# A change to a kernel

A Trainium2 kernel in Tile. Each change is traced through the code before it is run; then its result is given, and at the end why.

## The inputs

From the reference program:

~~~python
D_MODEL = 1024
BATCH = 1
SEQ = 256
DEPTH = 1
GRID_W = 64
DA_HEADS = 4
DA_HEAD_DIM = 64
DA_V_DIM = 2 * DA_HEAD_DIM
DA_WIDTH = DA_HEADS * DA_V_DIM
Q_BLOCK = 128
ROPE_THETA = 10000.0
NA_HEADS = 8
NA_HEAD_DIM = 64
NA_WIDTH = NA_HEADS * NA_HEAD_DIM
NA_KH_MAX = 8
NA_KW = 16
N_BRANCHES = 2
IN_COLS = 3 * DA_WIDTH + 3 * NA_WIDTH + N_BRANCHES * D_MODEL
IN_SPLITS = (DA_WIDTH, 2 * DA_WIDTH, 3 * DA_WIDTH,
             3 * DA_WIDTH + NA_WIDTH, 3 * DA_WIDTH + 2 * NA_WIDTH,
             3 * DA_WIDTH + 3 * NA_WIDTH)
N_EXPERTS = 32
TOP_K = 4
D_EXPERT = 1024
SWIGLU_ALPHA = 1.702
SWIGLU_LIMIT = 7.0
MOE_BLOCK = 256
LN_EPS = 1e-5
RMS_EPS = 1e-5
DEEPNORM_ALPHA = (2 * DEPTH) ** 0.25
DEEPNORM_BETA = (8 * DEPTH) ** -0.25
kernel_name = "hybrid_diffattn_natten_moe_deepnorm"
_drawn_inputs = setup_inputs
def setup_inputs(seed: int = 0) -> dict:
    key = jax.random.key(seed)
    ks = jax.random.split(key, 24)
    L = DEPTH
    f32 = jnp.float32
    def nrm(k, shape, s):
        return jax.random.normal(k, shape, f32) * s
    col_scale = jnp.concatenate([
        jnp.ones((2 * DA_WIDTH,), f32), jnp.full((DA_WIDTH,), DEEPNORM_BETA, f32),
        jnp.ones((2 * NA_WIDTH,), f32), jnp.full((NA_WIDTH,), DEEPNORM_BETA, f32),
        jnp.ones((N_BRANCHES * D_MODEL,), f32)])
    return {
        "x": nrm(ks[0], (BATCH, SEQ, D_MODEL), 1.0),
        "w_in": nrm(ks[1], (L, D_MODEL, IN_COLS), D_MODEL ** -0.5) * col_scale,
        "b_in": nrm(ks[2], (L, IN_COLS), 0.02),
        "lambda_q1": nrm(ks[3], (L, DA_HEAD_DIM), 0.1),
        "lambda_k1": nrm(ks[4], (L, DA_HEAD_DIM), 0.1),
        "lambda_q2": nrm(ks[5], (L, DA_HEAD_DIM), 0.1),
        "lambda_k2": nrm(ks[6], (L, DA_HEAD_DIM), 0.1),
        "subln_g": 1.0 + nrm(ks[7], (L, DA_V_DIM), 0.02),
        "rpb": nrm(ks[8], (L, NA_HEADS, 2 * NA_KH_MAX - 1, 2 * NA_KW - 1), 0.02),
        "w_branch_da": nrm(ks[9], (L, DA_WIDTH, D_MODEL), DA_WIDTH ** -0.5),
        "w_branch_na": nrm(ks[10], (L, NA_WIDTH, D_MODEL), NA_WIDTH ** -0.5),
        "w_out": nrm(ks[11], (L, D_MODEL, D_MODEL), D_MODEL ** -0.5) * DEEPNORM_BETA,
        "ln1_g": 1.0 + nrm(ks[12], (L, D_MODEL), 0.02),
        "ln1_b": nrm(ks[13], (L, D_MODEL), 0.02),
        "w_router": nrm(ks[14], (L, D_MODEL, N_EXPERTS), D_MODEL ** -0.5),
        "b_router": nrm(ks[15], (L, N_EXPERTS), 0.01),
        "w_mlp1": nrm(ks[16], (L, N_EXPERTS, D_MODEL, 2 * D_EXPERT), D_MODEL ** -0.5),
        "b_mlp1": nrm(ks[17], (L, N_EXPERTS, 2 * D_EXPERT), 0.02),
        "w_mlp2": nrm(ks[18], (L, N_EXPERTS, D_EXPERT, D_MODEL), D_EXPERT ** -0.5) * DEEPNORM_BETA,
        "b_mlp2": nrm(ks[19], (L, N_EXPERTS, D_MODEL), 0.02),
        "ln2_g": 1.0 + nrm(ks[20], (L, D_MODEL), 0.02),
        "ln2_b": nrm(ks[21], (L, D_MODEL), 0.02),
    }
def setup_inputs(seed=0):
    import zlib
    import numpy as np
    out = dict(_drawn_inputs(seed))
    spreads = {}
    factors = {'lambda_q1': 4.462,
     'lambda_k1': 3.372,
     'lambda_q2': 47.733,
     'subln_g': 4.156,
     'rpb': 48.772,
     'b_router': 3.014,
     'b_mlp1': 8.0,
     'b_mlp2': 6.504,
     'ln2_g': 8.718,
     'ln2_b': 8.107}
    for name, (base, spread) in spreads.items():
        noise = np.random.default_rng([zlib.crc32(name.encode()), seed]).standard_normal(out[name].shape)
        drawn = base * np.exp(spread * noise) if base else spread * noise
        out[name] = __import__('jax').numpy.asarray(drawn.astype(out[name].dtype))
    for name, factor in factors.items():
        out[name] = (out[name] * factor).astype(out[name].dtype)
    return out
~~~

## The kernel

This version passes the check below. Parts that the changes do not touch are left out, as marked.

~~~python
import math
from contextlib import ExitStack
import concourse.bass as bass
import concourse.tile as tile
from concourse import mybir
from concourse._compat import with_exitstack
from concourse.masks import make_identity
F32 = mybir.dt.float32
F32R = mybir.dt.float32r
I32 = mybir.dt.int32
AF = mybir.ActivationFunctionType
ALU = mybir.AluOpType
AX = mybir.AxisListType
T = 256
D = 1024
NE = 32
CAP = 64
RING = 5
SPL = 2
ALPHA = 2.0 ** 0.25
LN_EPS = 1e-5
LAM_INIT = 0.8 - 0.6 * math.exp(-0.3 * 0)
LIMIT = 7.0
SIG = 1.702
NEG = -1.0e30
@with_exitstack
def block_kernel(ctx: ExitStack, tc: tile.TileContext, x, xT, w_in, cols_in, b_v, lam_v,
                 rpbx, w_da, w_na, w_out, ln1_g, ln1_b, w_router, b_router,
                 w1, b1, w2, b2, ln2_g, ln2_b, consts, out):
    nc = tc.nc
    keep = ctx.enter_context(tc.tile_pool(name="keep", bufs=1))
    ringp = ctx.enter_context(tc.tile_pool(name="ring", bufs=RING))
    splp = ctx.enter_context(tc.tile_pool(name="spl", bufs=SPL))
    big = ctx.enter_context(tc.tile_pool(name="big", bufs=1))
    pp = ctx.enter_context(tc.tile_pool(name="pp", bufs=1, space=bass.MemoryType.PSUM))
    def act(o, i, f=AF.Copy, **kw):
        return nc.scalar.activation(o, i, f, **kw)
    def tt(o, a, b, op):
        return nc.vector.tensor_tensor(out=o, in0=a, in1=b, op=op)
    def bc(src, parts=128):
        n = src.shape[-1]
        return bass.AP(tensor=src.tensor, offset=src.offset, ap=[[0, parts], [1, n]])
    chunks = []
    for g in range(10):
        for s in range(2):
            chunks.append((w_in[s * 512:(s + 1) * 512, g * 512:(g + 1) * 512]
                           .rearrange("(k p) c -> p k c", p=128), 4))
    for half in range(2):
        for w in (w_da, w_na):
            chunks.append((w[:, half * 512:(half + 1) * 512].rearrange("(k p) c -> p k c", p=128), 4))
    for s in range(4):
        chunks.append((w_out[s * 256:(s + 1) * 256, :].rearrange("(k p) c -> p k c", p=128), 2))
    N1 = len(chunks)
    def m1c(e, u):
        return w1[e, u * 256:(u + 1) * 256, :].rearrange("(p r) c -> p r c", p=128)
    def m2c(e, u):
        return w2[e, u * 512:(u + 1) * 512, :].rearrange("(p k) c -> p k c", p=128)
    seq = []
    for e in range(NE + 1):
        if e < NE:
            seq += [("m1", e, c) for c in range(8)]
        if e:
            seq += [("m2", e - 1, c) for c in range(4)]
    queue = list(range((N1 + len(seq)) // 2))
    ring = {}
    home = {}
    def spl_tile():
        return splp.tile([128, 4096], F32, name="ring2", tag="sp")
    def ring_tile():
        return ringp.tile([128, 4096], F32, name="ring")
    def feed(where=ring_tile):
        if not queue:
            return
        u = queue.pop(0)
        t = where()
        home[u] = where
        for s in range(2):
            ring[2 * u + s] = t[:, s * 2048:(s + 1) * 2048]
        if 2 * u < N1:
            for i in (2 * u, 2 * u + 1):
                src, k = chunks[i]
                v = ring[i].rearrange("p (k c) -> p k c", k=k)
                if i == 0:
                    for j in range(4):
                        nc.sync.dma_start(v[:, j], src[:, j])
                        load_x(j)
                elif i < 3:
                    for j in range(2):
                        nc.sync.dma_start(v[:, 2 * j:2 * j + 2], src[:, 2 * j:2 * j + 2])
                else:
                    nc.sync.dma_start(v, src)
            return
        kind, e, c = expert_unit(u)
        if kind == "m1":
            nc.sync.dma_start(t.rearrange("p (r c) -> p r c", r=2), m1c(e, c // 2))
        else:
            v, src = t.rearrange("p (k c) -> p k c", k=4), m2c(e, c // 2)
            n = 2 if e == NE - 1 else 4
            for k in range(0, 4, n):
                nc.sync.dma_start(v[:, k:k + n], src[:, k:k + n])
    def expert_unit(u):
        return seq[2 * u - N1]
    half = [None]
    lnt = []
    def feed_half(s):
        if s == 0:
            half[0] = queue.pop(0) if queue else None
        u = half[0]
        if u is None:
            return
        home[u] = "half"
        kind, e, c = expert_unit(u)
        t = ring[2 * u + s] = big.tile([128, 2048], F32, name="ring5", tag=("nh", "xl")[s])
        if kind == "m1":
            nc.sync.dma_start(t, m1c(e, c // 2)[:, s])
        else:
            nc.sync.dma_start(t.rearrange("p (k c) -> p k c", k=2), m2c(e, c // 2)[:, 2 * s:2 * s + 2])
    def refill(i):
        where = home[i // 2]
        if where == "half":
            feed_half(i % 2)
        elif i % 2:
            if not queue and where is not ring_tile and not lnt:
                load_ln2(where())
            else:
                feed(where)
    parts = {}
    def split_tile():
        t = splp.tile([128, 2, 2, 1024], F32R, name="sp", tag="sp")
        return [[t[:, u, n] for n in range(2)] for u in range(2)]
    def split(i):
        if i < N1 and (i, 0) not in parts:
            t = split_tile()
            for u in range(2):
                s = ring[i][:, u * 1024:(u + 1) * 1024]
                ws = t[u]
                act(ws[0], s)
                tt(ws[1], s, ws[0].bitcast(F32), ALU.subtract)
                k = chunks[i][1] // 2
                parts[i, u] = [w.rearrange("p (k c) -> p k c", k=k) for w in ws]
    def wsplit(i):
        k = chunks[i][1] // 2
        p = [parts.pop((i, u)) for u in range(2)]
        return [lambda r, cols=slice(None), n=n: p[r // k][n][:, r % k, cols] for n in range(2)]
    ident = keep.tile([128, 128], F32, name="ident")
    lstrict = keep.tile([128, 128], F32, name="lstrict")
    ones = keep.tile([128, 128], F32, name="ones")
    eps = keep.tile([128, 1], F32, name="eps")
    warm = keep.tile([128, 1], F32, name="warm")
    maskM = keep.tile([128, 2, NE], F32, name="maskM")
    gates = keep.tile([128, 2, NE], F32, name="gates")
    posm = keep.tile([128, 2, NE], F32, name="posm")
    most = keep.tile([1, 1], I32, name="most")
    wr = keep.tile([128, 8, NE], F32, name="wr")
    br = keep.tile([1, 2, NE], F32, name="br")
    gbx = keep.tile([128, 2, 8], F32, name="gbx")
    make_identity(nc, ident)
    nc.vector.memset(ones, 1.0)
    nc.vector.memset(eps, LN_EPS)
    act(warm, eps, AF.Exp)
    nc.gpsimd.affine_select(out=lstrict, in_=ones, compare_op=ALU.is_gt, fill=0.0, base=0,
                            pattern=[[1, 128]], channel_multiplier=-1)
    def preload(f, after):
        act(warm[0:1], after, f, scale=0.0, bias=eps[0:1])
    after = {}
    def at(key, f, *a):
        after.setdefault(key, []).append((f, a))
    def run_after(key):
        for f, a in after.pop(key, ()):
            f(*a)
    p1_scope = ctx.enter_context(ExitStack())
    p1 = p1_scope.enter_context(tc.tile_pool(name="p1", bufs=1))
    xTt = big.tile([128, 8, T], F32, name="xTt", tag="an")
    col = keep.tile([128, 57], F32, name="col")
    binT, gcol, g1col, b1col = col[:, 0:40], col[:, 40:41], col[:, 41:49], col[:, 49:57]
    cst = p1.tile([128, 2 * T + 64], F32, name="cst")
    cs = cst[:, 0:2 * T].rearrange("p (a t) -> p a t", a=2)
    msk = cst[:, 2 * T:]
    lamt = p1.tile([128, 4, 64], F32, name="lamt")
    def load_x(q):
        nc.sync.dma_start(xTt[:, 2 * q:2 * q + 2],
                          xT[256 * q:256 * q + 256, :].rearrange("(k p) t -> p k t", p=128))
    p = pp.tile([128, 512], F32, name="tp", bufs=1)
    for j in range(10):
        nc.tensor.matmul(p[:, 0:128], lhsT=ones, rhs=ones, start=True, stop=True)
    bv = [p1.tile([128, 1, 512], F32, name="bv", tag="nb", bufs=3) for j in range(2)]
    for i in range(RING):
# ... lines 188 to 195 left out
    XH = big.tile([128, 8, T], F32R, name="XH", tag="xh")
    XL = big.tile([128, 8, T], F32R, name="XL", tag="xl")
# ... lines 198 to 207 left out
    nlam = p1.tile([128, 1], F32, name="nlam")
    lt = p1.tile([128, 2, 64], F32, name="lt")
    ls = p1.tile([128, 2], F32, name="ls")
    def neg_lam():
        tt(lt[:, 0], lamt[:, 0], lamt[:, 1], ALU.mult)
        tt(lt[:, 1], lamt[:, 2], lamt[:, 3], ALU.mult)
        nc.vector.tensor_reduce(out=ls, in_=lt, axis=AX.X, op=ALU.add)
        act(ls, ls, AF.Exp)
        tt(nlam, ls[:, 1:2], ls[:, 0:1], ALU.subtract)
        nc.vector.tensor_scalar(nlam, nlam, -LAM_INIT, None, op0=ALU.add)
        nc.vector.tensor_scalar(gcol, gcol, 1.0 - LAM_INIT, None, op0=ALU.mult)
    qq = big.tile([128, 2, 8, T], F32, name="qq", tag="qq")
    qk_da, qk_na = qq[:, 0], qq[:, 1]
    vv = big.tile([128, 2, 2, 512], F32, name="vv", tag="v")
    vt = [vv[:, j] for j in range(2)]
    pj = {}
    def proj_t(i):
        g, s = divmod(i, 2)
        wh, wl = wsplit(i)
        if s == 0:
            pj[g] = pp.tile([128, 4, T], F32, name="pj", bufs=2)
        for k in range(4):
            kk = s * 4 + k
            for c in range(4):
                cc = slice(c * 128, (c + 1) * 128)
                for j, (a, b) in enumerate(((wh, XH), (wl, XH), (wh, XL))):
                    nc.tensor.matmul(pj[g][:, c], lhsT=a(k, cc), rhs=b[:, kk],
                                     start=(kk == 0 and j == 0 and c % 2 == 0),
                                     stop=(kk == 7 and j == 2), skip_group_check=True)
    def proj_v(i):
        g, s = divmod(i, 2)
        wh, wl = wsplit(i)
        if s == 0:
            pj[g] = pp.tile([128, 2, 512], F32, name="pj", bufs=2)
        for k in range(4):
            kk = s * 4 + k
            for h in range(2):
                hh = slice(h * 128, (h + 1) * 128)
                for j, (a, b) in enumerate(((XH, wh), (XH, wl), (XL, wh))):
                    nc.tensor.matmul(pj[g][:, h], lhsT=a[:, kk, hh], rhs=b(k),
                                     start=(kk == 0 and j == 0), stop=(kk == 7 and j == 2),
                                     skip_group_check=True)
    def evac_t(g, dst, f=AF.Identity):
        for c in range(4):
            act(dst[:, c], pj[g][:, c], f, bias=binT[:, 4 * g + c:4 * g + c + 1])
    def rope(dst, g):
        cb = cs[:, 0:1].to_broadcast([128, 2, T])
        for u in range(2):
            qb = p1.tile([128, 2, T], F32, name="qb", tag="pr", bufs=2)
# ... lines 257 to 259 left out
            tm = p1.tile([128, 2, T], F32, name="tm", tag="w", bufs=2)
            for r in range(4):
                a, b = 32 * r, 32 * (r ^ 1)
                tt(tm[b:b + 32], qb[a:a + 32], cs[a:a + 32, 1:2].to_broadcast([32, 2, T]), ALU.mult)
            d = dst[:, 2 * u:2 * u + 2]
            tt(d, qb, cb, ALU.mult)
            tt(d, d, tm, ALU.add)
    def evac_v(g, j):
        tt(vt[j], pj[g], bv[j].to_broadcast([128, 2, 512]), ALU.add)
    SC, W, WT = {}, {}, {}
    aTsq = big.tile([128, 2, 4, T], F32, name="aTsq", tag="nh")
    aT, sq = aTsq[:, 0], aTsq[:, 1]
    PV = {}
    def da_scores(h):
        for c in range(2):
            SC[h, c] = pp.tile([128, 2, T], F32, name="sc", bufs=2)
        for q in range(2):
            for c in range(2):
                cc = slice(c * 64, (c + 1) * 64)
                nc.tensor.matmul(SC[h, c][:, q], lhsT=qk_da[cc, h, q * 128:(q + 1) * 128],
                                 rhs=qk_da[cc, 4 + h, :], start=True, stop=True)
    def da_softmax(h):
        pr = {}
        sms = {}
        for c in range(2):
            sc = SC.pop((h, c))
            sm = sms[c] = p1.tile([128, 4, 2], F32, name="sm", bufs=4)
            nc.vector.tensor_reduce(out=sm[:, 0], in_=sc, axis=AX.X, op=ALU.max)
            nc.vector.tensor_scalar(sm[:, 1], sm[:, 0], -0.125, None, op0=ALU.mult)
            pr[c] = p1.tile([128, 2, T], F32, name="pr", bufs=2)
# ... lines 290 to 293 left out
        W[h] = p1.tile([128, 2, T], F32, name="w", bufs=2)
# ... lines 295 to 299 left out
    def w_transpose(key):
        w = W.pop(key)
        tp = pp.tile([128, 2, T], F32, name="tp", bufs=1)
        for q in range(2):
            for k in range(2):
                nc.tensor.transpose(tp[:, k, q * 128:(q + 1) * 128], w[:, q, k * 128:(k + 1) * 128], ident)
        WT[key] = p1.tile([128, 2, T], F32, name="wt", bufs=2)
        act(WT[key], tp)
    def da_pv(h):
        wt = WT.pop(h)
        pv = pp.tile([128, T], F32, name="pv", bufs=1)
        for k in range(2):
            nc.tensor.matmul(pv, lhsT=vt[0][:, k, h * 128:(h + 1) * 128], rhs=wt[:, k],
                             start=(k == 0), stop=(k == 1))
        act(aT[:, h], pv)
        act(sq[:, h], aT[:, h], AF.Square)
    AA = big.tile([128, 2, 4, T], F32R, name="AA", tag="an")
    AH, AL = AA[:, 0], AA[:, 1]
    def da_norm(u):
        hh = slice(2 * u, 2 * u + 2)
        ms = pp.tile([128, 2, T], F32, name="tp", bufs=1)
        nc.tensor.matmul(ms, lhsT=ones, rhs=sq[:, hh], start=True, stop=True)
        rs = p1.tile([128, 2, T], F32, name="tm", tag="w", bufs=2)
        act(rs, ms, AF.Sqrt, scale=1.0 / 128.0, bias=eps)
        nc.vector.reciprocal(out=rs, in_=rs)
        nc.vector.scalar_tensor_tensor(out=rs, in0=aT[:, hh], scalar=gcol, in1=rs,
                                       op0=ALU.mult, op1=ALU.mult)
        act(AH[:, hh], rs)
        tt(AL[:, hh], rs, AH[:, hh].bitcast(F32), ALU.subtract)
    NB = {}
    def na_bias(h):
        NB[h] = p1.tile([128, 2, T], F32, name="nb", bufs=3)
        nc.sync.dma_start(NB[h], rpbx[h].rearrange("(q p) k -> p q k", p=128))
        v = NB[h].rearrange("p q (r c) -> p (q r) c", c=64)
        nc.gpsimd.tensor_tensor(out=v, in0=v, in1=msk[:, None, :].to_broadcast([128, 8, 64]), op=ALU.add)
    def na_scores(p):
        for s in range(2):
            SC["n", 2 * p + s] = pp.tile([128, 2, T], F32, name="sc", bufs=2)
        for q in range(2):
            for s in range(2):
                rr = slice(s * 64, s * 64 + 64)
                nc.tensor.matmul(SC["n", 2 * p + s][:, q], lhsT=qk_na[rr, p, q * 128:(q + 1) * 128],
                                 rhs=qk_na[rr, 4 + p, :], start=True, stop=True)
    def na_softmax(h):
        sc = SC.pop(("n", h))
        nb = NB.pop(h)
        s = p1.tile([128, 2, T], F32, name="pr", bufs=2)
        nc.vector.scalar_tensor_tensor(out=s, in0=sc, scalar=0.125, in1=nb, op0=ALU.mult, op1=ALU.add)
        sm = p1.tile([128, 4, 2], F32, name="sm", bufs=4)
        nc.vector.tensor_reduce(out=sm[:, 0], in_=s, axis=AX.X, op=ALU.max)
        nc.vector.tensor_scalar(sm[:, 1], sm[:, 0], -1.0, None, op0=ALU.mult)
        w = p1.tile([128, 2, T], F32, name="w", bufs=2)
# ... lines 352 to 357 left out
    NN = []
    def na_alloc():
        n = big.tile([128, 2, 4, T], F32R, name="NN", tag="nh")
        NN.extend((n[:, 0], n[:, 1]))
    def na_pv(p):
        wt = [WT.pop(("n", 2 * p + s)) for s in range(2)]
        pv = pp.tile([128, T], F32, name="pv", bufs=1)
        for k in range(2):
            for s in range(2):
                h = 2 * p + s
                nc.tensor.matmul(pv[s * 64:s * 64 + 64], lhsT=vt[1][:, k, h * 64:(h + 1) * 64], rhs=wt[s][:, k],
                                 start=(k == 0), stop=(k == 1), skip_group_check=True)
        act(NN[0][:, p], pv)
        tt(NN[1][:, p], pv, NN[0][:, p].bitcast(F32), ALU.subtract)
    G = {}
    YB = {}
    MT = {}
    def gate_alloc(n):
        G[n] = qq[:, "ab".index(n)]
    def gate(n, g, half, f):
        evac_t(g, G[n][:, 4 * half:4 * half + 4], f)
    def branch(i):
        half, n = divmod(i - 20, 2)
        wh, wl = wsplit(i)
        h_, l_ = ((AH, AL), NN)[n]
        y = pp.tile([128, 4, T], F32, name="pj", bufs=2)
        YB[half, n] = y
        for c in range(4):
            cc = slice(c * 128, (c + 1) * 128)
            for k in range(4):
                for j, (a, b) in enumerate(((wh, h_), (wl, h_), (wh, l_))):
                    nc.tensor.matmul(y[:, c], lhsT=a(k, cc), rhs=b[:, k],
                                     start=(k == 0 and j == 0 and c % 2 == 0),
                                     stop=(k == 3 and j == 2), skip_group_check=True)
    def gate_a(half):
        y = YB[half, 0]
        for u in range(2):
            g = slice(4 * half + 2 * u, 4 * half + 2 * u + 2)
            tt(G["a"][:, g], G["a"][:, g], y[:, 2 * u:2 * u + 2], ALU.mult)
    def merge(half):
        y = YB[half, 1]
        if half == 0:
            MT["h"] = big.tile([128, 8, T], F32R, name="MH", tag="xh")
            MT["l"] = big.tile([128, 8, T], F32R, name="ML", tag="xl")
        gb = G["b"]
        for u in range(2):
            g = slice(4 * half + 2 * u, 4 * half + 2 * u + 2)
            tt(gb[:, g], gb[:, g], y[:, 2 * u:2 * u + 2], ALU.mult)
            tt(gb[:, g], gb[:, g], G["a"][:, g], ALU.add)
            act(MT["h"][:, g], gb[:, g])
            tt(MT["l"][:, g], gb[:, g], MT["h"][:, g].bitcast(F32), ALU.subtract)
    OUT = {}
    def outproj(steps):
        ws = {s: wsplit(24 + s) for s in steps}
        if 0 in steps:
            for t in range(2):
                for h in range(2):
                    nm = ("sc", "sc", "tp", "pv")[2 * t + h]
                    OUT[t, h] = pp.tile([128, 512], F32, name=nm, bufs=2 if nm == "sc" else 1)
        for t in range(2):
            tk = slice(t * 128, (t + 1) * 128)
            for h in range(2):
                hs = slice(h * 512, (h + 1) * 512)
                for s in steps:
                    wh, wl = ws[s]
                    for k in range(2):
                        kk = 2 * s + k
                        for j, (a, b) in enumerate(((MT["h"], wh), (MT["h"], wl), (MT["l"], wh))):
                            nc.tensor.matmul(OUT[t, h], lhsT=a[:, kk, tk], rhs=b(k, hs),
                                             start=(kk == 0 and j == 0), stop=(kk == 7 and j == 2),
                                             skip_group_check=True)
    late = {}
    def late_loads():
        late["x"] = big.tile([128, 2, D], F32, name="xres", tag="an")
        nc.sync.dma_start(late["x"], x.rearrange("(q p) d -> p q d", p=128))
    def router_loads():
        nc.sync.dma_start(wr, w_router.rearrange("(k p) e -> p k e", p=128))
        nc.sync.dma_start(br[:, 0], b_router.rearrange("(o e) -> o e", o=1))
        for j, src in enumerate((ln1_g, ln1_b)):
            nc.gpsimd.dma_start(gbx[:, j].rearrange("p (c r) -> p c r", r=2), src.rearrange("(c p r) -> p c r", p=128, r=2))
    def router_fold():
        p = pp.tile([128, 512], F32, name="tp", bufs=1)
        for k in range(8):
            nc.tensor.matmul(p[0:1, 0:NE], lhsT=b1col[:, k:k + 1], rhs=wr[:, k], start=(k == 0), stop=(k == 7))
        tt(br[:, 1], br[:, 0], p[0:1, 0:NE], ALU.add)
        tt(wr, wr, g1col.rearrange("p (k o) -> p k o", o=1).to_broadcast([128, 8, NE]), ALU.mult)
    at(2, rope, qk_da[:, 0:4], 0)
    at(5, neg_lam)
# ... lines 446 to 457 left out
    at(12, na_alloc)
    for p, i in enumerate((12, 13, 15, 16)):
        for h in (2 * p, 2 * p + 1):
            at(i - 2, na_bias, h)
# ... lines 462 to 481 left out
    for i in range(N1):
        if i + 1 < N1:
            split(i + 1)
        if i < 20:
# ... lines 486 to 492 left out
        refill(i)
        if i == N1 - 1:
            feed_half(1)
            for j in range(SPL):
                feed(spl_tile)
        run_after(i)
        if i == 18:
            p1_scope.close()
            p2 = ctx.enter_context(tc.tile_pool(name="p2", bufs=1))
            p2b = ctx.enter_context(tc.tile_pool(name="p2b", bufs=1))
            last = ctx.enter_context(tc.tile_pool(name="last", bufs=1))
            feed(lambda: last.tile([128, 4096], F32, name="ring4"))
        if i == 23:
            feed_half(0)
            feed(lambda: big.tile([128, 4096], F32, name="ring3", tag="qq"))
    slot = p2.tile([128, CAP], F32, name="slot")
    slotp = p2.tile([128, 1], F32, name="slotp")
    stack = p2.tile([128, NE], F32R, name="stack")
    for j in range(2):
        nc.gpsimd.iota(slotp[j * CAP:(j + 1) * CAP], pattern=[[0, 1]], base=1, channel_multiplier=1,
                       allow_small_or_imprecise_dtypes=True)
    for j in range(3):
        nc.vector.tensor_copy(stack[j * NE:(j + 1) * NE], ident[:NE, :NE])
    nc.gpsimd.iota(slot, pattern=[[1, CAP]], base=1, channel_multiplier=0,
                   allow_small_or_imprecise_dtypes=True)
    order = ctx.enter_context(ExitStack())
    order.enter_context(tc.manual_schedule())
    xn = late["x"]
    st = [keep.tile([128, 2, 6], F32, name="bnst", bufs=2) for t in range(2)]
    mv = [keep.tile([128, 4], F32, name="bnmv", bufs=2) for t in range(2)]
    def cut(h):
        return slice(h * 512, (h + 1) * 512)
    def residual(t, h):
        v = xn[:, t, cut(h)]
        nc.vector.scalar_tensor_tensor(out=v, in0=v, scalar=ALPHA, in1=OUT[t, h], op0=ALU.mult, op1=ALU.add)
        nc.vector.bn_stats(out=st[t][:, h, :], in_=v)
    def normal(t):
        m = mv[t]
        nc.vector.bn_aggr(out=m[:, 0:2], in_=st[t])
        act(m[:, 2:3], m[:, 1:2], AF.Sqrt, bias=eps)
        nc.vector.reciprocal(out=m[:, 3:4], in_=m[:, 2:3])
        for h in range(2):
            v = xn[:, t, cut(h)]
            nc.vector.tensor_scalar(v, v, m[:, 0:1], m[:, 3:4], op0=ALU.subtract, op1=ALU.mult)
    x1T = big.tile([128, 8, T], F32, name="x1T", tag="xh")
    lgs = {}
    def turn(t):
        pt = [pp.tile([128, 4, 128], F32, name="sc", bufs=2) for u in range(2)]
        for u in range(2):
            for k in range(4):
                nc.tensor.transpose(pt[u][:, k], xn[:, t, (4 * u + k) * 128:(4 * u + k + 1) * 128], ident)
            act(x1T[:, 4 * u:4 * u + 4, t * 128:(t + 1) * 128], pt[u])
    def logits(t):
        pl = lgs[t] = pp.tile([128, 512], F32, name=("tp", "pv")[t], bufs=1)
        for k in range(8):
            nc.tensor.matmul(pl[:, 0:NE], lhsT=x1T[:, k, t * 128:(t + 1) * 128], rhs=wr[:, k], start=(k == 0), stop=False)
        nc.tensor.matmul(pl[:, 0:NE], lhsT=ones[0:1], rhs=br[:, 1], start=False, stop=True)
    m8s = {}
    def choose(t):
        pl = lgs[t][:, 0:NE]
        m8 = m8s[t] = keep.tile([128, 8], F32, name="m8", bufs=2)
        nc.vector.max(out=m8, in_=pl)
        lr = keep.tile([128, NE], F32, name="lr", bufs=2)
        top = keep.tile([128, 8], F32, name="top", bufs=2)
        nc.vector.memset(top[:, 4:8], -3.0e38)
        nc.vector.tensor_copy(top[:, 0:4], m8[:, 0:4])
        nc.vector.match_replace(out=lr, in_to_replace=top, in_values=pl, imm_value=-3.4e38)
        tt(maskM[:, t], lr, pl, ALU.not_equal)
    def keep_logits(t):
        lg = keep.tile([128, NE], F32, name="lg", bufs=2)
        nm = keep.tile([128, 2], F32, name="nm", bufs=2)
        nc.vector.tensor_copy(lg, lgs[t][:, 0:NE])
        nc.vector.tensor_scalar(nm[:, 0:1], m8s[t][:, 0:1], -1.0, None, op0=ALU.mult)
        lgs[t] = lg, nm
    PC = {}
    def count(t):
        PC[t] = pp.tile([128, 512], F32, name="sc", bufs=2)
        if t == 1:
            nc.tensor.matmul(PC[t][:, 0:NE], lhsT=ones, rhs=maskM[:, 0], start=True, stop=False)
        nc.tensor.matmul(PC[t][:, 0:NE], lhsT=lstrict, rhs=maskM[:, t], start=(t == 0), stop=True)
    def place(t):
        nc.vector.scalar_tensor_tensor(out=posm[:, t], in0=PC[t][:, 0:NE], scalar=1.0, in1=maskM[:, t],
                                       op0=ALU.add, op1=ALU.mult)
    def softmax_gates():
        for t in range(2):
            lg, nm = lgs[t]
            ex = keep.tile([128, NE], F32, name="ex", bufs=2)
# ... lines 580 to 582 left out
            nc.vector.reciprocal(out=nm[:, 1:2], in_=nm[:, 1:2])
            nc.vector.tensor_scalar(gates[:, t], ex, nm[:, 1:2], None, op0=ALU.mult)
            if t == 1:
                preload(AF.Sigmoid, ex[0:1, 0:1])
        pn = pp.tile([128, 512], F32, name="pv", bufs=1)
        for t in range(2):
            nc.tensor.matmul(pn[0:1, 0:NE], lhsT=ones[:, 0:1], rhs=maskM[:, t], start=(t == 0), stop=(t == 1))
        cmax = keep.tile([1, 1], F32, name="cmax")
        nc.vector.tensor_reduce(out=cmax, in_=pn[0:1, 0:NE], axis=AX.X, op=ALU.max)
        nc.vector.tensor_copy(most, cmax)
    P, XS, HP, HS, OP, AS, GT, GS = {}, {}, {}, {}, {}, {}, {}, {}
    xs = []
    def gather_alloc(g):
        if not xs:
            xs.append(big.tile([128, 2, 8, 2, CAP], F32, name="XS", tag="xh"))
        P[g] = p2.tile([128, 2, 2, CAP], F32, name="P", tag="P", bufs=1)
        XS[g] = xs[0][:, g % 2]
    def pick(g, ts=slice(0, 2)):
        v = posm[:, ts, 2 * g:2 * g + 2].rearrange("p t (e o) -> p t e o", o=1)
        n = slot.rearrange("p (o u c) -> p o u c", o=1, u=1)
        shape = [128, v.shape[1], 2, CAP]
        return tt(P[g][:, ts], n.to_broadcast(shape), v.to_broadcast(shape), ALU.is_equal)
    def gather(g, k0):
        px = pp.tile([128, 2, 2, CAP], F32, name="pv" if k0 % 4 else "tp", bufs=1)
        for u in range(2):
            k = k0 + u
            for t in range(2):
                v = xn[:, t].rearrange("q (c p r) -> q c r p", p=128, r=2)[:, k // 2, k % 2]
                nc.tensor.matmul(px[:, u], lhsT=v, rhs=P[g][:, t], start=(t == 0), stop=(t == 1))
        for u in range(2):
            k = k0 + u
            act(XS[g][:, k], px[:, u], AF.Identity, scale=gbx[:, 0, k:k + 1], bias=gbx[:, 1, k:k + 1])
    rows = p2.tile([128, 512], F32R, name="rows")
    def token_rows():
        z = p2b.tile([128, 2, 3, NE], F32, name="z", tag="gl", bufs=2)
        hi = z[:, :, 0].bitcast(F32R)
        nc.vector.tensor_copy(hi, gates)
        tt(z[:, :, 1], gates, z[:, :, 0], ALU.subtract)
        nc.vector.tensor_copy(z[:, :, 2], posm)
        nc.vector.memset(rows[0:64, 256:512].bitcast(F32), 0.0)
        nc.vector.memset(rows[64:96, 0:256].bitcast(F32), 0.0)
        return z
    def token_rows_turn(z):
        p = pp.tile([128, 2, 128], F32, name="pv", bufs=1)
        for t in range(2):
            nc.tensor.transpose(p[0:96, t], z[:, t].rearrange("p a e -> p (a e)"), ident)
        v = p.rearrange("p t n -> p (t n)")
        act(rows[0:64, 0:256], v[0:64])
        act(rows[64:96, 256:512], v[64:96])
    def onehot(e):
        p = pp.tile([128, 512], F32, name="pv", bufs=1)
        nc.tensor.matmul(p, lhsT=stack[0:96, e:e + 1].to_broadcast([96, 128]), rhs=rows[0:96], start=True, stop=True)
        GT[e] = p2b.tile([128, 256], F32R, name="GT", bufs=2)
        nc.vector.tensor_scalar(GT[e], p[:, 256:512], slotp[:, 0:1], None, op0=ALU.is_equal)
        GS[e] = keep.tile([128, 1], F32, name="GS", bufs=3)
        w = p2b.tile([128, 4 * CAP], F32, name="as", bufs=2)
        nc.vector.scalar_tensor_tensor(out=w, in0=GT[e].bitcast(F32), scalar=1.0, in1=p[:, 0:256], op0=ALU.mult,
                                       op1=ALU.mult, accum_out=GS[e])
    bT = []
    def bias_load():
        bT.append(big.tile([64, 1024], F32, name="b1r", tag="v"))
        nc.gpsimd.dma_start(bT[0], b1.rearrange("e (h n) -> (e h) n", h=2))
        bT.append(p2.tile([128, 2, 8, NE], F32, name="bT", bufs=1))
    def bias_turn(s):
        v = bT[0].rearrange("r (p j k s) -> r s k j p", j=2, k=2, s=2)
        p = pp.tile([128, 2, 2, NE, 2], F32, name="sc", bufs=2)
        for k in range(2):
            for j in range(2):
                nc.tensor.transpose(p[:, k, j].rearrange("p e h -> p (e h)"), v[:, s, k, j], ident[:64, :64])
        v = p.rearrange("p k j e h -> p (k j) e h")
        for h in range(2):
            act(bT[1][:, h, 4 * s:4 * s + 4], v[:, :, :, h])
    hsas = []
    def m1(i, e, c):
        if c == 0:
            for h in range(2):
                HP[h] = pp.tile([128, 512], F32, name="sc", bufs=2)
        w = ring[i].rearrange("q (h p j n) -> q h j p n", h=2, j=2, n=4)
        for h in range(2):
            for j in range(2):
                nc.tensor.matmul(HP[h][j * CAP:(j + 1) * CAP], lhsT=XS[e // 2][:, c, e % 2], rhs=w[:, h, j],
                                 start=(c == 0), stop=(c == 7), skip_group_check=True)
        refill(i)
        if c == 7:
            if not hsas:
                hsas.append(big.tile([128, 4, 512], F32, name="hsas", tag="v"))
# ... lines 669 to 671 left out
    def activate(e):
        AS[e] = hsas[0][:, 2 + e % 2].rearrange("p (a k c) -> p a k c", a=4, k=2)
        w = []
        for h in range(2):
            v = HS[e][:, h].rearrange("q (p k s) -> q s k p", k=2, s=2)
            nm = "sc" if e else ("tp", "pv")[h]
            p = pp.tile([128, 2, 2, 128], F32, name=nm, bufs=2 if e else 1)
            for s in range(2):
                for k in range(2):
                    nc.tensor.transpose(p[:, s, k], v[:, s, k], ident)
            gl = p2b.tile([128, 2, 4 * CAP], F32, name="gl", bufs=2)
            b = bT[1][:, h, :, e:e + 1].to_broadcast([128, 8, CAP])
            tt(gl.rearrange("p s (k c) -> p (s k) c", c=CAP), p.rearrange("p s k (j c) -> p (s k j) c", c=CAP), b,
               ALU.add)
            g, l = gl[:, 0], gl[:, 1]
            s = p2b.tile([128, 4 * CAP], F32, name="as", bufs=2)
            nc.vector.tensor_scalar(g, g, LIMIT, None, op0=ALU.min)
            act(s, g, AF.Sigmoid, scale=SIG)
            nc.vector.tensor_scalar(l, l, -LIMIT, LIMIT, op0=ALU.max, op1=ALU.min)
            w.append((g, l, s))
# ... lines 692 to 699 left out
    def m2(i, e, c):
        if c == 0:
            OP[e] = pp.tile([128, 512], F32, name="tp", bufs=1)
        for k in range(2):
            for j in range(2):
                n = k * 1024 + j * 512
                nc.tensor.matmul(OP[e][j * CAP:(j + 1) * CAP], lhsT=AS[e][:, c, k], rhs=ring[i][:, n:n + 512],
                                 start=(c + k == 0), stop=(c == 3 and k == 1), skip_group_check=True)
        refill(i)
        if c == 3:
            gate_o(e)
    OHL = {}
    def gate_o(e):
        oh = p2b.tile([128, 512], F32R, name="oh", bufs=1)
        ol = p2b.tile([128, 512], F32R, name="ol", bufs=1)
        act(oh, OP[e], scale=GS[e])
        nc.vector.scalar_tensor_tensor(out=ol, in0=OP[e], scalar=GS[e], in1=oh.bitcast(F32),
                                       op0=ALU.mult, op1=ALU.subtract)
        OHL[e] = oh, ol
    def combine(e):
        for n, w in enumerate(OHL[e]):
            for t in range(2):
                for j in range(2):
                    r = slice(j * CAP, (j + 1) * CAP)
                    nc.tensor.matmul(Y[t][:, j], lhsT=GT[e][r, t * 128:(t + 1) * 128], rhs=w[r], start=(e + n == 0),
                                     stop=False, skip_group_check=True)
    x1p = []
    def x1_load():
        gb = p2b.tile([4, 512], F32, name="gb", tag="oh", bufs=1)
        for j, src in enumerate((ln1_g, ln1_b)):
            nc.gpsimd.dma_start(gb[2 * j:2 * j + 2], src.rearrange("(h n) -> h n", h=2))
        x1p[:] = [gb, p2b.tile([128, 512], F32, name="x1p", tag="ol", bufs=1)]
    def x1_part(t, h, j):
        p = pp.tile([128, 512], F32, name="pv", bufs=1)
        gb, v = x1p
        nc.tensor.matmul(p, lhsT=ident[0:4, 2 * j + h:2 * j + h + 1].to_broadcast([4, 128]), rhs=gb, start=True, stop=True)
        tt(v, v if j else xn[:, t, cut(h)], p, ALU.add if j else ALU.mult)
    def y_x1(t, h):
        nc.tensor.matmul(Y[t][:, h], lhsT=lstrict, rhs=x1p[1], start=False, stop=False, skip_group_check=True)
    yb = []
    def y_bias_load():
        for h in range(2):
            yb.append(p2b.tile([64, 512], F32, name="b2t", tag="gl", bufs=2))
            for j in range(2):
                nc.gpsimd.dma_start(yb[h][j * NE:(j + 1) * NE], b2[:, cut(h)])
    def y_bias(h):
        bh = p2b.tile([64, 512], F32R, name="bh", tag="oh", bufs=1)
        bl = p2b.tile([64, 512], F32R, name="bl", tag="ol", bufs=1)
        act(bh, yb[h])
        tt(bl, yb[h], bh.bitcast(F32), ALU.subtract)
        for t in range(2):
            for w in bh, bl:
                nc.tensor.matmul(Y[t][:, h], lhsT=rows[0:64, t * 128:(t + 1) * 128], rhs=w, start=False, stop=False,
                                 skip_group_check=True)
    def load_ln2(t):
        t = t.rearrange("p (a d) -> p a d", a=4)
        lnt.extend((t[:, 0:2], t[:, 2:4]))
        for j, src in enumerate((ln2_g, ln2_b)):
            nc.gpsimd.dma_start(lnt[0][0:1, j], bc(src, 1))
    def spread_ln2(j, h):
        p = pp.tile([128, 512], F32, name="pv", bufs=1)
        nc.tensor.matmul(p, lhsT=ones[0:1], rhs=lnt[0][0:1, j, cut(h)], start=True, stop=True)
        act(lnt[0][:, j, cut(h)], p)
    def row_stats(h):
        for t in range(2):
            nc.vector.bn_stats(out=st[t][:, h, :], in_=Y[t][:, h])
    for e in range(NE):
        if e:
            at(("m1", e, 2), onehot, e)
            at(("m2", e - 1, 0), activate, e)
        at(("m1", e + 2, 1) if e + 2 < NE else ("m2", e + 1, 1) if e + 1 < NE else ("m2", e, 3), combine, e)
        g = e // 2 + 1
        if g < NE // 2:
            if e % 2 == 0:
                at(("m1", e, 4), gather_alloc, g)
                at(("m1", e, 4), pick, g)
            for k in ((0, 2), (4, 6))[e % 2] if e > 1 else ((0,), (2, 4, 6))[e]:
                at(("m1", e, 5 if e else 7), gather, g, k)
    late_z = []
    def gates_late():
        preload(AF.Exp, mv[1][0:1, 2:3])
        softmax_gates()
        late_z.append(token_rows())
    at(("m1", 0, 2), gates_late)
    at(("m1", 0, 4), lambda: token_rows_turn(late_z[0]))
    at(("m1", 1, 1), lambda: nc.gpsimd.tensor_scalar(lstrict, ident, ALPHA, None, op0=ALU.mult))
    for e in range(4):
        t, h = divmod(e, 2)
        at(("m1", e + 3, 1), x1_load)
        at(("m1", e + 3, 3), x1_part, t, h, 0)
        at(("m1", e + 3, 4), x1_part, t, h, 1)
        at(("m1", e + 3, 6), y_x1, t, h)
    at(("m1", 1, 3), onehot, 0)
    at(("m1", 1, 1), activate, 0)
    at(("m1", 8, 3), y_bias_load)
    at(("m1", 8, 4), y_bias, 0)
    at(("m1", 8, 6), y_bias, 1)
    for j in range(2):
        for h in range(2):
            at(("m2", NE - 2, 2 * j + h), spread_ln2, j, h)
    at(("m2", NE - 1, 3), row_stats, 0)
    Y = [pp.tile([128, 2, 512], F32, name="pj", bufs=2) for t in range(2)]
    bias_load()
    residual(0, 0)
    residual(0, 1)
    normal(0)
    residual(1, 0)
    residual(1, 1)
    turn(0)
    logits(0)
    normal(1)
    choose(0)
    turn(1)
# ... lines 813 to 825 left out
    bias_turn(1)
    m1(N1, *seq[0][1:])
    gather(0, 2)
    m1(N1 + 1, *seq[1][1:])
    gather(0, 4)
    m1(N1 + 2, *seq[2][1:])
    gather(0, 6)
    for j, (kind, e, c) in enumerate(seq):
        if j > 2:
            (m1 if kind == "m1" else m2)(N1 + j, e, c)
        run_after((kind, e, c))
    order.close()
    assert not after
    def rest(e, cols):
        for j in range(2):
            pos = p2b.tile([128, 128], F32, name="rpos", tag="as", bufs=2)
            nc.gpsimd.iota(pos, pattern=[[1, 128]], base=CAP + 1 + 128 * j, channel_multiplier=0,
                           allow_small_or_imprecise_dtypes=True)
            ohg = big.tile([128, 2, 2, 128], F32, name="rohg", tag="xh")
            oh, og = ohg[:, 0], ohg[:, 1]
            for t in range(2):
                nc.vector.tensor_scalar(oh[:, t], pos, cols[:, 0, t, 0:1], None, op0=ALU.is_equal)
                nc.vector.tensor_scalar(og[:, t], pos, cols[:, 0, t, 0:1], cols[:, 1, t, 0:1],
                                        op0=ALU.is_equal, op1=ALU.mult)
            gt = p2b.tile([128, 2, 128], F32, name="rgt", tag="GT", bufs=2)
            p = pp.tile([128, 2, 128], F32, name="pv", bufs=1)
            for t in range(2):
                nc.tensor.transpose(p[:, t], og[:, t], ident)
            act(gt, p)
            xga = big.tile([128, 2, 8, 128], F32, name="rxg", tag="v")
            xg = xga[:, 0]
            for u in range(2):
                p = pp.tile([128, 4, 128], F32, name="sc", bufs=2)
                for k in range(4):
                    kk = 4 * u + k
                    for t in range(2):
                        nc.tensor.matmul(p[:, k], lhsT=xn[:, t, kk * 128:(kk + 1) * 128], rhs=oh[:, t],
                                         start=(t == 0), stop=(t == 1))
                    act(xg[:, kk], p[:, k], AF.Identity, scale=g1col[:, kk:kk + 1], bias=b1col[:, kk:kk + 1])
            aT = xga[:, 1]
            def load(src, q):
                t = ringp.tile([128, 2, 4, 512], F32, name="rw", tag="ring")
                w = [t[:, u] for u in range(2)]
                for u in range(2):
                    nc.sync.dma_start(w[u], src[bass.ds(e, 1), u * 512:(u + 1) * 512, q * 512:(q + 1) * 512]
                                      .rearrange("o (k p) c -> p (o k) c", p=128))
                return w
            for q in range(4):
                w = load(w1, q)
                p = pp.tile([128, 512], F32, name="tp", bufs=1)
                for k in range(8):
                    nc.tensor.matmul(p, lhsT=xg[:, k], rhs=w[k // 4][:, k % 4], start=(k == 0), stop=(k == 7))
                hb = p2b.tile([128, 256, 2], F32, name="rh", tag="oh", bufs=1)
                src = b1[bass.ds(e, 1), q * 512:(q + 1) * 512]
                nc.sync.dma_start(hb.rearrange("p a b -> p (a b)"), src.to_broadcast([128, 512]))
                tt(hb, hb, p.rearrange("p (a b) -> p a b", b=2), ALU.add)
                g = p2b.tile([128, 2, 256], F32, name="rg", tag="ol", bufs=1)
                nc.vector.tensor_scalar(g[:, 0], hb[:, :, 0], LIMIT, None, op0=ALU.min)
                nc.vector.tensor_scalar(hb[:, :, 1], hb[:, :, 1], -LIMIT, LIMIT, op0=ALU.max, op1=ALU.min)
                act(g[:, 1], g[:, 0], AF.Sigmoid, scale=SIG)
                nc.vector.scalar_tensor_tensor(out=g[:, 0], in0=hb[:, :, 1], scalar=1.0, in1=g[:, 0],
                                               op0=ALU.add, op1=ALU.mult)
                tt(g[:, 0], g[:, 0], g[:, 1], ALU.mult)
                p = pp.tile([128, 2, 128], F32, name="pv", bufs=1)
                for u in range(2):
                    nc.tensor.transpose(p[:, u], g[:, 0, u * 128:(u + 1) * 128], ident)
                act(aT[:, 2 * q:2 * q + 2], p)
            for h in range(2):
                w = load(w2, h)
                p = pp.tile([128, 512], F32, name="tp", bufs=1)
                for k in range(8):
                    nc.tensor.matmul(p, lhsT=aT[:, k], rhs=w[k // 4][:, k % 4], start=(k == 0), stop=(k == 7))
                o = p2b.tile([128, 512], F32, name="ro", tag="oh", bufs=1)
                act(o, p)
                for t in range(2):
                    nc.tensor.matmul(Y[t][:, h], lhsT=gt[:, t], rhs=o, start=False, stop=False, skip_group_check=True)
    n_most = nc.values_load(most[0:1, 0:1], min_val=0, max_val=T)
    with tc.If(n_most > CAP):
        cn = p2.tile([128, 2, 2, 2, NE + 1], F32, name="rcols", tag="P", bufs=1)
# ... lines 905 to 921 left out
    nmr = keep.tile([128, 1], F32, name="nmr")
    nc.vector.scalar_tensor_tensor(out=nmr, in0=mv[1][:, 0:1], scalar=-1.0, in1=mv[1][:, 3:4],
                                   op0=ALU.mult, op1=ALU.mult)
    for t, h in ((1, 1), (0, 0), (0, 1), (1, 0)):
        v, y, m = fin[:, t, cut(h)], Y[t][:, h], mv[t]
        g, b = [lnt[:, j, cut(h)] for j in range(2)]
        if (t, h) == (1, 1):
            act(v, y, AF.Identity, scale=m[:, 3:4], bias=nmr)
            nc.gpsimd.tensor_tensor(out=v, in0=v, in1=g, op=ALU.mult)
            nc.gpsimd.tensor_tensor(out=v, in0=v, in1=b, op=ALU.add)
        else:
            nc.vector.scalar_tensor_tensor(out=v, in0=y, scalar=m[:, 0:1], in1=g, op0=ALU.subtract, op1=ALU.mult)
            nc.vector.scalar_tensor_tensor(out=v, in0=v, scalar=m[:, 3:4], in1=b, op0=ALU.mult, op1=ALU.add)
        (nc.sync, nc.scalar)[h].dma_start(out[t * 128:(t + 1) * 128, cut(h)], v)
def layouts(inp):
# ... lines 937 to 943 left out
    b = a["b_in"][0]
    r["cols_in"] = np.concatenate([b.reshape(40, 128), a["subln_g"], a["ln1_g"].reshape(8, 128),
                                  a["ln1_b"].reshape(8, 128)]).T
    r["b_v"] = np.stack([b[1024:1536], b[2560:3072]])
    r["lam_v"] = np.concatenate([a[k][0] for k in ("lambda_q1", "lambda_k1", "lambda_q2", "lambda_k2")])
    q = np.arange(T)
    row = q[None, :] // 64 - q[:, None] // 64 + 7
    col = np.clip(q[None, :] % 64 - q[:, None] % 64 + 15, 0, 30)
    r["rpbx"] = np.ascontiguousarray(a["rpb"][0][:, row, col])
    r["w_da"] = a["w_branch_da"][0]
    r["w_na"] = a["w_branch_na"][0]
    r["w_out"] = a["w_out"][0]
    r["ln1_g"], r["ln1_b"] = a["ln1_g"][0], a["ln1_b"][0]
    r["w_router"], r["b_router"] = a["w_router"][0], a["b_router"][0]
    r["w1"], r["b1"] = a["w_mlp1"][0], a["b_mlp1"][0]
# ... lines 959 to 970 left out
def kernel(**inputs):
# ... lines 972 to 976 left out
    for name, v in layouts(inputs).items():
        v = np.ascontiguousarray(v)
        arrays[f"in_{name}_dram"] = v
        args.append(nc.dram_tensor(f"in_{name}_dram", v.shape, mybir.dt.from_np(v.dtype),
                                   kind="ExternalInput").ap())
    o = nc.dram_tensor("out_0_dram", (T, D), F32, kind="ExternalOutput").ap()
# ... lines 983 to 987 left out
~~~

## The check

Each version is built for the chip and then run in the instruction-level simulator with its race detector on. The run must end, and the outputs must be finite and agree with the reference within bounds. A version can fail by a data race, a semaphore race, a deadlock, NaN or inf, wrong values, a read of memory that it has not written, or a refusal by the build. The simulator fills memory that was never written with NaN and refuses most reads of bytes that still belong to an earlier tile. Tile gives a tile its slot at its first write; tiles of one tag take their slots in the order in which the code first writes them, while other ready work may be reordered; a deadlock over slots is found when the kernel is built.

## Change 1, to the kernel above

~~~diff
--- before.py
+++ after.py
@@ -100,10 +100,11 @@
                 nc.sync.dma_start(v[:, k:k + n], src[:, k:k + n])
     def expert_unit(u):
         return seq[2 * u - N1]
-    half = [None]
+    half = [N1 // 2]
+    queue.remove(N1 // 2)
     lnt = []
     def feed_half(s):
-        if s == 0:
+        if s == 0 and N1 // 2 in home:
             half[0] = queue.pop(0) if queue else None
         u = half[0]
         if u is None:
@@ -544,9 +545,15 @@
             act(x1T[:, 4 * u:4 * u + 4, t * 128:(t + 1) * 128], pt[u])
     def logits(t):
         pl = lgs[t] = pp.tile([128, 512], F32, name=("tp", "pv")[t], bufs=1)
+        nc.tensor.matmul(pl[:, 0:NE], lhsT=ones[0:1], rhs=br[:, 1], start=True, stop=False)
+        if t == 0:
+            keep_clock(2)
         for k in range(8):
-            nc.tensor.matmul(pl[:, 0:NE], lhsT=x1T[:, k, t * 128:(t + 1) * 128], rhs=wr[:, k], start=(k == 0), stop=False)
-        nc.tensor.matmul(pl[:, 0:NE], lhsT=ones[0:1], rhs=br[:, 1], start=False, stop=True)
+            nc.tensor.matmul(pl[:, 0:NE], lhsT=x1T[:, k, t * 128:(t + 1) * 128], rhs=wr[:, k], start=False, stop=(k == 7))
+    def keep_clock(n):
+        p = pp.tile([128, 512], F32, name="sc", bufs=2)
+        for j in range(n):
+            nc.tensor.matmul(p, lhsT=MT["h"][:, 0, 0:128], rhs=MT["h"][:, 0:2], start=True, stop=True)
     m8s = {}
     def choose(t):
         pl = lgs[t][:, 0:NE]
@@ -724,18 +731,18 @@
                     nc.tensor.matmul(Y[t][:, j], lhsT=GT[e][r, t * 128:(t + 1) * 128], rhs=w[r], start=(e + n == 0),
                                      stop=False, skip_group_check=True)
     x1p = []
-    def x1_load():
-        gb = p2b.tile([4, 512], F32, name="gb", tag="oh", bufs=1)
-        for j, src in enumerate((ln1_g, ln1_b)):
-            nc.gpsimd.dma_start(gb[2 * j:2 * j + 2], src.rearrange("(h n) -> h n", h=2))
-        x1p[:] = [gb, p2b.tile([128, 512], F32, name="x1p", tag="ol", bufs=1)]
     def x1_part(t, h, j):
+        gb = p2b.tile([128, 4, 128], F32, name="gb", tag="oh", bufs=1)
+        for k in range(4):
+            act(gb[:, k], ident, scale=(g1col, b1col)[j][:, 4 * h + k:4 * h + k + 1])
         p = pp.tile([128, 512], F32, name="pv", bufs=1)
-        gb, v = x1p
-        nc.tensor.matmul(p, lhsT=ident[0:4, 2 * j + h:2 * j + h + 1].to_broadcast([4, 128]), rhs=gb, start=True, stop=True)
+        nc.tensor.matmul(p, lhsT=ones, rhs=gb.rearrange("p k c -> p (k c)"), start=True, stop=True)
+        if j == 0:
+            x1p[:] = [p2b.tile([128, 512], F32, name="x1p", tag="ol", bufs=1)]
+        v = x1p[0]
         tt(v, v if j else xn[:, t, cut(h)], p, ALU.add if j else ALU.mult)
     def y_x1(t, h):
-        nc.tensor.matmul(Y[t][:, h], lhsT=lstrict, rhs=x1p[1], start=False, stop=False, skip_group_check=True)
+        nc.tensor.matmul(Y[t][:, h], lhsT=lstrict, rhs=x1p[0], start=False, stop=False, skip_group_check=True)
     yb = []
     def y_bias_load():
         for h in range(2):
@@ -785,10 +792,9 @@
     at(("m1", 1, 1), lambda: nc.gpsimd.tensor_scalar(lstrict, ident, ALPHA, None, op0=ALU.mult))
     for e in range(4):
         t, h = divmod(e, 2)
-        at(("m1", e + 3, 1), x1_load)
-        at(("m1", e + 3, 3), x1_part, t, h, 0)
-        at(("m1", e + 3, 4), x1_part, t, h, 1)
-        at(("m1", e + 3, 6), y_x1, t, h)
+        at(("m1", 9 + e, 2), x1_part, t, h, 0)
+        at(("m1", 9 + e, 4), x1_part, t, h, 1)
+        at(("m1", 9 + e, 6), y_x1, t, h)
     at(("m1", 1, 3), onehot, 0)
     at(("m1", 1, 1), activate, 0)
     at(("m1", 8, 3), y_bias_load)
~~~

### Trace

1. The hunks in order.
   - `half = [N1 // 2]`, `queue.remove(N1 // 2)` and the new condition in `feed_half`: which expert unit goes to the half tiles (tags "nh" and "xl" of `big`).
   - `logits`: the bias matmul moves to the front with `start=True`, the loop ends the group, and `keep_clock(2)` is called for t = 0.
   - `keep_clock`: a new PSUM tile of tag "sc" (bufs=2), two matmuls that read `MT["h"]` (tag "xh", bufs=1).
   - `x1_load` is removed; `x1_part` builds `gb` (tag "oh") from `ident` and `g1col`/`b1col`, and `x1p` (tag "ol") becomes a one-element list.
   - `y_x1` reads `x1p[0]`.
   - The schedule keys move from `e + 3` to `9 + e`, steps 2, 4 and 6.

2. The queue. `N1` is 20 + 4 + 4 = 28 and `seq` has 32·8 + 32·4 = 384 entries, so `queue` is 0..205 and unit 14 is removed. Unit 14 is the first expert unit, chunks 28 and 29 of the ring index. Assuming that the partly hidden loop `for i in range(RING)` feeds units 0 to 4, odd i of 1..17 brings units 5..13. At i = 18 `last` formerly got 14 and now gets 15; i = 19, 21 and 23 give 16, 17 and 18. Does anything skip or repeat? At i = 23, `feed_half(0)` finds `14 in home` false, keeps u = 14, sets `home[14] = "half"` and loads `ring[28]`. The tag "qq" tile gets 19, as it did before. At i = 27 `refill` feeds, then `feed_half(1)` loads `ring[29]`. From unit 19 on the order is the old one.

3. Later trips of the half tiles. `m1(28)` ends in `refill(28)`, whose home is "half", so `feed_half(0)` now sees 14 in `home` and pops the next unit. `refill(29)` calls `feed_half(1)`, which uses that same unit. At the end an empty queue gives None and both calls return. The tag order is also kept: "nh" passes from `NN`, last read by `branch(23)`, which comes before the feed; "xl" passes from `ML`, whose tile call stays where it was. The hidden part of the loop holds the outproj calls and is not judged. Unit 15 has both halves in one `last` tile, which its two m1 steps read as `ring[30]` and `ring[31]`. This hunk closes.

4. `logits` group. The first matmul `lhsT=ones[0:1], rhs=br[:, 1], start=True` writes the 32 columns on all 128 partitions, and the eight that follow add with `start=False`. `br[:, 1]` is written by `router_fold`, defined earlier; its call is not among the printed lines. Nothing else on TensorE opens a group in the "tp" bank between them, since `keep_clock` writes an "sc" bank. As the PSUM page of the Trainium skill states, the first matmul's flag clears the bits only over its own bank, so the sum is right.

5. `keep_clock`, operands. `lhsT` is [128, 128] and `rhs` is `MT["h"][:, 0:2]`, 2·256 = 512 columns, one 2 KiB bank of float32. Both operands are F32R, and `outproj` already uses slices of `MT["h"]` as `lhsT`. The output is never read, which is harmless. Legality of the operands raises nothing.

6. `keep_clock`, the memory it reads. Who owns tag "xh" at that moment? The tag has bufs=1 and is taken in turn by `XH`, `MH`, `x1T`, `XS` and, in `rest`, `rohg`. The printed calls run `turn(0)` and then `logits(0)`. In `turn(0)`, the line `act(x1T[:, 4 * u:4 * u + 4, t * 128:(t + 1) * 128], pt[u])` is the first write of `x1T`, so there `x1T` must take the slot of `MH`. A tile is released only after all its accessors, and the two matmuls of `keep_clock` are now accessors of `MH`. So the first ScalarE copy of `turn(0)` must wait for matmuls that the code writes after it. In the old code the last reader of `MH` was `outproj`, well before.

7. Could those matmuls simply run first? The copy waits for TensorE, and TensorE's queue after the transposes is: bias matmul, `keep_clock`, logits. The bias matmul needs its "tp" slot, held by `OUT[1, 0]`; `residual(1, 0)` reads that on VectorE before `turn(0)` in the code, so it comes free. The `SBUF` side alone therefore looks satisfiable by an engine order, leaving aside that the slot would have to be handed over ahead of its release in the written order.

8. The PSUM side. `p = pp.tile([128, 512], F32, name="sc", bufs=2)` needs one of two "sc" slots. `turn(0)` has taken both: `pt` is a list of two "sc" tiles, each filled by four transposes, after `OUT[0, 0]` and `OUT[0, 1]` were read by `residual(0, 0)` and `residual(0, 1)`. `pt[0]` is released by its only reader, the copy into `x1T` with u = 0; `pt[1]` by the copy with u = 1. Both of those write `x1T`.

9. The loop closes on itself:
   - the copy of `pt[0]` needs the "xh" slot, hence the release of `MH`;
   - the release of `MH` needs `keep_clock`'s matmuls;
   - their tile needs an "sc" slot, hence the copy of `pt[0]` (or of `pt[1]`, which writes the same `x1T`).

   No order of ready work breaks this, and `tc.manual_schedule()` is already entered, so each engine's written order holds anyway. The bias matmul placed in front changes nothing in it. There is no other "sc" slot: bufs stays 2, and tiles of a tag are written in code order.

10. `x1_part`, briefly. `gb[:, k]` is `ident` scaled per partition by column 4h + k of `g1col` or `b1col`, which `cols_in` lays out as `reshape(8, 128)` transposed; the ones matmul spreads the diagonal to all rows, giving ln1 entries 512h + 128k + c. `x1p[0]` is set at j = 0 before `v` is read at j = 1 and in `y_x1`. The removed DMA takes no other reader with it.

11. New keys. At ("m1", 9 + e, 2), `combine(7 + e)` has already run at step 1 and read its "oh" and "ol" tiles; the next `gate_o` comes at the m2 steps after step 6, so both slots are free between. `onehot` shares "pv" and finishes with it. `lstrict` became the scaled identity at ("m1", 1, 1). `y_bias` for m1 8 ends before 9. These places hold.

12. Weighing. The feed, the regrouped bias and the reworked x1 path compute the same values. The cycle between the "xh" slot and the two "sc" slots is certain on every schedule and sits before the first expert; the remaining way out would be a builder that frees `MH` before its last reader, which would turn it into a read of another tile's bytes. The forecast is a deadlock over slots, found when the kernel is built.

Verdict before the run: it deadlocks (chance of passing: 4 in 100).

### Result

The version deadlocked.

~~~text
DeadlockException: Deadlock detected!
Tile x1T_2043 (needed by I-2069, InstActivation from kernel.py::37) is waiting for a slot of tag 'xh' of pool 'big' (bufs=1); all of that tag's slots are held by MH_1755.
Tile sc_2077 (needed by I-2078, InstMatmult from kernel.py::556) is waiting for a slot of tag 'sc' (without tag= or offset=, a tile's tag is its name) of pool 'pp' (bufs=2); all of that tag's slots are held by sc_2063, sc_2064.
Tile ring5_2177 (needed by I-2178, InstDMACopy from kernel.py::116) is waiting for a slot of tag 'nh' of pool 'big' (bufs=1); all of that tag's slots are held by ring5_1899.
If the tiles on a line above must be live at the same time, raise bufs= for their tag or give some of them another tag.
  line 989, in kernel: with tile.TileContext(nc) as tc:
~~~

## Trying a fix

Step 9 found this fault: `x1T_2043` waits for "xh", held by `MH_1755`, while `sc_2077` of `keep_clock` waits for `sc_2063` and `sc_2064`. `ring5_2177` waits downstream, behind the unread `ring5_1899`. `keep_clock` needs permanent operands: `ones`, as in the opening warm-up matmuls.

~~~diff
--- before.py
+++ after.py
@@ -554,5 +554,5 @@
         p = pp.tile([128, 512], F32, name="sc", bufs=2)
         for j in range(n):
-            nc.tensor.matmul(p, lhsT=MT["h"][:, 0, 0:128], rhs=MT["h"][:, 0:2], start=True, stop=True)
+            nc.tensor.matmul(p[:, 0:128], lhsT=ones, rhs=ones, start=True, stop=True)
     m8s = {}
     def choose(t):
~~~

With `ones` as both operands, `MH` has no reader after `outproj`, so `x1T` can take "xh", the copies release both `pt` tiles, and the "sc" tile of `keep_clock` follows. Its output stays unread, and `turn(1)` can reuse its slot after the matmuls. No tile is added. A second fault in the moved x1 path or in the hidden lines remains possible, but the printed order shows none. A pass is expected. Chance of passing: 90 in 100.

The patched version passed the check.

The run confirms that the patch cures the fault in the check; the patched version was not run on a chip. `keep_clock` and its place survive, but each matmul now writes 128 columns from F32 operands, where it wrote 512 from F32R. "needs permanent operands" is too strong: any written SBUF tile of fitting shape would serve if no tile first written before `keep_clock` needs its slot. By the printed code, calling `keep_clock` before `turn(0)` would also break the cycle; that was not tried.

## Why change 1 failed

The deciding rule is Tile's release rule, together with the `bufs` counts in the code: a tile keeps its slot until its last accessor, and a tag has only `bufs` slots. Before the change the last reader of `MH` was `outproj`, which precedes `turn(0)`, so "xh" was free when `x1T` was first written, and no "sc" tile stood between `turn(0)` and the logits matmuls.

On a chip. The build stops while the instructions are being ordered, so no program exists and nothing reaches a chip.

The trace in hindsight. The forecast was right. Steps 6, 8 and 9 decided it, and they hold. In step 12, "the same values" holds only up to rounding, since the bias and the x1 terms are now added in another order.

Step 2 rested on the partly hidden `for i in range(RING)` loop, and step 3 left the hidden outproj calls unjudged. The recounted 28 chunks, 384 `seq` entries and 206 units hold. The patched version keeps the feed, bias and x1 hunks, so the result settles those places together as passing this check, though no run tested one of them alone.

To carry over. When a change adds an access to an old tile, check whether a later tile of the same tag that needs its slot is first written before that access, and whether the new instruction waits, through a slot of its own or otherwise, on that write.
